# A change to a kernel

A Trainium2 kernel in raw Bass. Each change is traced through the code before it is run; then its result is given, and at the end why.

## The inputs

From the reference program:

~~~python
D_MODEL = 1024
BATCH = 1
SEQ = 512
DEPTH = 1
GRID_W = 64
CTX_LEN = 256
HEAD_DIM = 64
ATTN_Q_HEADS = 8
ATTN_KV_HEADS = 2
ATTN_GROUP = ATTN_Q_HEADS // ATTN_KV_HEADS
WINDOW = 128
ATTN_BLOCK = 128
ROPE_BASE = 10000.0
DN_HEADS = 8
DN_HEAD_DIM = 64
CONV_W = 3
CHUNK = 64
N_DIR = 2
D_FF = 4 * D_MODEL
EPS = 1e-6
NEG_INF = -1e30
ATTN_WIDTH = ATTN_Q_HEADS * HEAD_DIM
KV_WIDTH = ATTN_KV_HEADS * HEAD_DIM
DN_WIDTH = DN_HEADS * DN_HEAD_DIM
IN_SPLITS = (ATTN_WIDTH, KV_WIDTH, KV_WIDTH, DN_WIDTH, DN_WIDTH, DN_WIDTH, DN_WIDTH,
             N_DIR * DN_HEADS, N_DIR * DN_HEADS, D_MODEL, D_MODEL)
IN_WIDTH = 4 * DN_WIDTH + ATTN_WIDTH + 2 * KV_WIDTH + 2 * N_DIR * DN_HEADS + 2 * D_MODEL
DEPTH_2 = 2
POOL_WIDTH = 512
POOL_WINDOWS = (2, 4, 8, 16)
POOL_GROUPS = len(POOL_WINDOWS)
POOL_GC = POOL_WIDTH // POOL_GROUPS
N_HEADS = 4
V_DIM = 2 * HEAD_DIM
QK_WIDTH = N_HEADS * 2 * HEAD_DIM
ATTN_WIDTH_2 = N_HEADS * V_DIM
MIX_WIDTH = POOL_WIDTH + ATTN_WIDTH_2
def setup_inputs(seed=0):
    out = dict(first_inputs(seed))
    for name, value in second_inputs(seed + 1).items():
        if name != "x":
            out[name + "_2"] = value
    return out
def setup_inputs(seed=0):
    import zlib
    import numpy as np
    out = dict(_drawn_inputs(seed))
    spreads = {}
    factors = {'ctx': 3.89,
     'g_norm1': 2.672,
     'q_norm_g': 8.0,
     'k_norm_g': 8.0,
     'attn_sink': 8.0,
     'dn_norm_g': 5.29,
     'g_mix_2': 7.854,
     'g_mlp_2': 4.124,
     'lam_q2_2': 5.594,
     'g_subln_2': 22.165}
    for name, (base, spread) in spreads.items():
        noise = np.random.default_rng([zlib.crc32(name.encode()), seed]).standard_normal(out[name].shape)
        drawn = base * np.exp(spread * noise) if base else spread * noise
        out[name] = __import__('jax').numpy.asarray(drawn.astype(out[name].dtype))
    for name, factor in factors.items():
        out[name] = (out[name] * factor).astype(out[name].dtype)
    return out
~~~

## The kernel

This version passes the check below. Parts that the changes do not touch are left out, as marked.

~~~python
from contextlib import ExitStack
from itertools import cycle
import numpy as np
import concourse.bass as bass
from concourse import mybir
F32 = mybir.dt.float32
F32R = mybir.dt.float32r
BF16 = mybir.dt.bfloat16
ALU = mybir.AluOpType
ACT = mybir.ActivationFunctionType
AXX = mybir.AxisListType.X
P = 128
KT = 8
T = 512
TC = 256
# ... lines 16 to 23 left out
CONSTS2 = (("perm2", 128), ("edge", 64))
CW = sum(w for _, w in CONSTS)
# ... lines 26 to 32 stand in the diff
    at, out = 0, {}
    for n, w in fields:
# ... lines 35 to 37 left out
class Sig:
    def __init__(self, handle):
        self.handle, self.n, self.at, self.counting = handle, 0, {}, True
    def __call__(self, name=None, by=1):
        self.n += by
        self.at[name] = self.n
        return self.handle, by
    def also(self, name):
        self.at[name] = self.n
# ... lines 47 to 55 left out
        self.views, self.by, self.at = views, by, {}
# ... lines 57 to 66 left out
        self.at[name] = b
# ... lines 68 to 73 left out
def build(nc, I, out):
    ctx = ExitStack()
    with ctx:
        sigs = []
        def sig(name):
            sigs.append(Sig(ctx.enter_context(nc.semaphore(name))))
            return sigs[-1]
        hi, lo = sig("piece_hi"), sig("piece_lo")
        acc = sig("tensor_done")
        act, dve, pool = sig("scalar_done"), sig("vector_done"), sig("gpsimd_done")
# ... lines 84 to 90 stand in the diff
        ws = sb("ws", [P, WSN, 2, 1024], F32R)
        hh = sb("hh", [P, 2, KT, T], F32R)
        xT = sb("xT", [P, KT, T])
        cst = sb("cst", [P, CW])
        mods = sb("mods", [P, 3, 48, 2])
        par1 = sb("par1", [P, PW1])
        par2 = sb("par2", [P, 2, PW2])
# ... lines 98 to 102 left out
        REST = 18432
# ... lines 104 to 108 left out
        ar, = region([("ar", [P, REST], F32)])
        hc1, = region([("hc1", [P, 2, KT, TC], F32R)])
        gg, yy = region([("gg", [P, 2, KT, T], F32R), ("yy", [P, 2, KT, T], F32R)])
        ctx2, hc2, ar2 = region([("ctx2", [P, KT, TC], F32), ("hc2", [P, 2, KT, TC], F32R),
                                 ("ar2", [P, REST - 6144], F32)])
        _, _, g2, gc2 = region([("pad_a", [P, KT, TC], F32), ("pad_b", [P, 2, KT, TC], F32R),
# ... lines 115 to 125 left out
        def Q(name):
            a, w = po[name]
            return par1[:, a:a + w]
        def Q2(name, layer):
            a, w = po2[name]
            return par2[:, layer, a:a + w]
# ... lines 132 to 135 left out
        def of(tile, at=0, sl=slice(None)):
# ... lines 137 to 144 left out
        def place(name):
# ... lines 146 to 150 left out
            before = [x for x in loads if x[1] == k]
            return k, before[-1][0] if before else None
        def comes(name, src, w):
            k, before = place(name)
            loads.append((name, k, src, w, before))
            return k
# ... lines 157 to 162 left out
        def hold(name):
            k, before = place(name)
            slots["held"][name] = k
            loads.append((name, k, None, 0, before))
            return raw[:, k, :]
# ... lines 168 to 177 stand in the diff
            dense(f"w1{i}", I["w_1"][i])
# ... lines 179 to 189 stand in the diff
        for i in range(1, 8):
            dense(f"mg{i}", I["w_mg"][i], cols=384)
        for i in range(2):
            dense(f"out{i}", I["w_out"][i])
# ... lines 194 to 204 left out
        def in_blocks(l, w):
# ... lines 206 to 211 left out
            b = comes(f"{tag}b", w[1], 4096)
            columns(f"{tag}b", b, [(0, (l, "q", 1)), (1, (l, "k", 2)), (2, (l, "q", 2)), (3, (l, "k", 3))])
            soft2[l] = hold(f"att{l}")
            c = comes(f"{tag}c", w[2], 4096)
# ... lines 216 to 228 stand in the diff
        for n, x in enumerate(pieces):
            first.setdefault(x[0], n)
        final = {x[0]: n for n, x in enumerate(pieces)}
        def w_of(n):
            _, _, _, pk, pc = pieces[n]
            return [ws[:, n % WSN, h, 0:pk * pc].rearrange("p (k c) -> p k c", k=pk) for h in range(2)]
        def sync_loads(e):
            for name, k, src, w, before in loads:
# ... lines 237 to 243 stand in the diff
        def split_hi(e, upto):
            while done["hi"] <= min(upto, len(pieces) - 1):
# ... lines 246 to 251 left out
        def split_lo(e, upto):
            while done["lo"] <= min(upto, len(pieces) - 1):
# ... lines 254 to 257 left out
                e.tensor_tensor(l, pieces[n][2], h.bitcast(F32), ALU.subtract).then_inc(*lo(n))
# ... lines 259 to 298 left out
                engine=mybir.EngineType.Activation, ins=[], outs=[]))
        mod = mods[:, 0, :, :]
# ... lines 301 to 329 stand in the diff
            for k in range(KT):
                g = (k % 4) * 32
                m = e.matmul(ps["ada", i][g:g + 32, :], c32[:, k, :], wv[:, k, :], start=k < 4, stop=k >= 4)
            m.then_inc(*acc(("ada", i)))
        def pe_ada_t(e, i):
            e.wait_ge(*act["ada", i])
            if i == 0:
                e.wait_ge(*come["ident"]["in"])
            for t in ps.take(("adaT", i)):
                e.wait_ge(*t)
            for m in range(4):
                sl = slice(m * 128, m * 128 + 128)
                t = e.transpose(ps["adaT", i][:, sl], ada_row[:, sl], C("ident"))
            t.then_inc(*acc(("adaT", i)))
        def act_ada(e, i):
            e.wait_ge(*acc["ada", i])
            if i:
# ... lines 347 to 355 stand in the diff
            e.wait_ge(*dve.prev())
            e.tensor_tensor(o, o, bias.rearrange("p (m o) -> p m o", o=1).to_broadcast([P, 4, 2]), ALU.add).then_inc(
                *dve(("mod", i)))
        def dve_gain(e, o, m, part_, j, g):
            e.scalar_tensor_tensor(o, m[:, part_ * 8:part_ * 8 + 8, j], 1.0, g, ALU.add, ALU.mult).then_inc(*dve())
# ... lines 361 to 364 left out
        def dve_square_sum(e, tag, k, bufs):
# ... lines 366 to 368 left out
            e.tensor_tensor(bufs[0], bufs[0], bufs[1], ALU.add).then_inc(*dve((tag, "sum", k)))
# ... lines 370 to 376 left out
        def act_root(e, name, o, src, scale):
            e.activation(o, src, ACT.Ln, scale=scale, bias=eps[0:o.shape[0], :]).then_inc(*act(name))
            e.wait_ge(*act.prev())
            e.activation(o, o, ACT.Exp, scale=-0.5).then_inc(*act((name, "root")))
# ... lines 381 to 388 left out
        def act_norm(e, tag, bv, dst, bufs):
            for k in range(KT):
                e.wait_ge(*dve[tag, "y", k])
                e.activation(dst[:, 0, k, :], bufs[k % 4], ACT.Identity, bias=bv(k)).then_inc(*act((tag, "hi", k)))
        def dve_norm(e, tag, x, r, av, bv, dst, bufs, stats=None):
            e.wait_ge(*act[stats or tag, "rs"])
            e.wait_ge(*dve.prev())
            for k in range(KT + 2):
# ... lines 397 to 401 left out
                if k >= 2:
                    e.wait_ge(*act[tag, "hi", k - 2])
                    e.scalar_tensor_tensor(dst[:, 1, k - 2, :], bufs[(k - 2) % 4], bv(k - 2),
                                           dst[:, 0, k - 2, :].bitcast(F32), ALU.add, ALU.subtract).then_inc(
                        *dve((tag, k - 2)))
        def act_head(e, name, dst, src, s, square, waits=()):
            e.wait_ge(*acc[name])
            for t in waits:
# ... lines 410 to 432 left out
        def dve_head_turn(e, name, n, dst, tables, r):
# ... lines 434 to 438 left out
            e.tensor_tensor(dst, dst, r, ALU.add).then_inc(*dve((name, "end")))
# ... lines 440 to 443 left out
        A1, A1c, A2, A2c = (mvec[:, 8 * i:8 * i + 8] for i in range(4))
# ... lines 445 to 452 left out
        sh1 = lambda j: lambda k: mod[:, k, j:j + 1]
        gain1, gain1c = lambda k: col(A1, k), lambda k: col(A1c, k)
        def pool_start(e):
            e.dma_start(par1[:, :], I["par1"]).then_inc(*come["par1"]("in", 16))
            e.dma_start(C("ident"), I["consts"][:, 0:128]).then_inc(*come["ident"]("in", 16))
# ... lines 458 to 464 stand in the diff
            e.dma_start(cs1, I["rope1"]).then_inc(*come["cs1"]("in", 16))
        first_squares = {"x1": (T, bufs_x), "c1": (TC, [ar[:, 9216 + i * 256:9472 + i * 256] for i in range(4)])}
        def act_first_squares(e, ks):
            for k in ks:
                if k > 3:
                    e.wait_ge(*acc["x1", "st", k - 4])
                e.activation(bufs_x[k % 4], xT[:, k, :], ACT.Square).then_inc(*act(("x1", "sq", k)))
        def dve_first_squares(e):
            e.wait_ge(*come["cx"]["in"])
# ... lines 474 to 488 left out
        def tensor_in(e):
# ... lines 490 to 498 left out
            pe_ada_t(e, 2)
            pe_first_sums(e, "c1", dve, range(8))
            pe_ada_t(e, 3)
# ... lines 502 to 508 stand in the diff
            act_first_squares(e, range(4))
# ... lines 510 to 516 left out
            e.wait_ge(*dve["a1"])
            act_norm(e, "x1", sh1(0), hh, bufs_x)
# ... lines 519 to 525 stand in the diff
                dve_ada(e, i)
            e.wait_ge(*dve["mod", 3])
            dve_gain(e, A1, mod, 1, 0, Q("gn1"))
            dve_gain(e, A1c, mod, 1, 1, Q("gn1"))
            dve.also("a1")
# ... lines 531 to 534 left out
            e.wait_ge(*come["cst"]["in"])
# ... lines 536 to 542 left out
        def tensor_qkv(e):
# ... lines 544 to 554 left out
            e.wait_ge(*come["cs1"]["in"])
# ... lines 556 to 573 left out
        def pe_conv(e, i):
            _, n, m, j, t, tc = convs[i]
            pe_tile(e, 7 + i, streams(n, m, tc is not None))
        def act_conv(e, n, m, j, k, dst):
# ... lines 578 to 580 left out
            e.activation(dst, ps[n, m, k][:, 0:dst.shape[1]], ACT.Identity, scale=w[:, 12 + j:13 + j]).then_inc(
                *act(("conv", n, m, k)))
        def dve_conv(e, n, m, j, k, dst):
            w, src, c = Q("convw"), ps[n, m, k], dst.shape[1]
            e.wait_ge(*act["conv", n, m, k])
            e.scalar_tensor_tensor(dst[:, 1:c], src[:, 0:c - 1], w[:, j:j + 1], dst[:, 1:c], ALU.mult,
                                   ALU.add).then_inc(*dve())
            e.wait_ge(*dve.prev())
            e.scalar_tensor_tensor(dst[:, 0:c - 1], src[:, 1:c], w[:, 24 + j:25 + j], dst[:, 0:c - 1], ALU.mult,
                                   ALU.add).then_inc(*dve((n, m, k)))
# ... lines 591 to 629 left out
        def act_conv_tile(e, i):
            _, n, m, j, t, tc = convs[i]
# ... lines 632 to 666 left out
        def dve_conv_tile(e, i):
            _, n, m, j, t, tc = convs[i]
# ... lines 669 to 688 left out
        def flow(f):
            i, g = flows[f]
            _, n, m, j, t, tc = convs[i]
# ... lines 692 to 745 left out
        def pe_attention_out(e, i, half):
            qb, t4, _ = items[i]
# ... lines 748 to 762 left out
        def pe_flow_part(e, f, k, banks):
            i, g = flows[f]
            n, m, _, _, dst = flow(f)
# ... lines 766 to 819 left out
        def act_silu(e, f):
            n, m, _, g, dst = flow(f)
# ... lines 822 to 827 left out
        def dve_silu(e, f):
            n, m, _, g, dst = flow(f)
# ... lines 830 to 960 left out
        def pe_tokens(e, i):
            src, srcc, _, n2 = turned[i]
# ... lines 963 to 1025 left out
        def vector_unit(e):
# ... lines 1027 to 1033 left out
            for i, f in enumerate(unit):
                if i + 2 < len(unit):
                    dve_unit_square(e, i + 2)
                n, _, _, _, x = flow(f)
# ... lines 1038 to 1077 left out
                                 stop=True)
            m.then_inc(*acc(name))
# ... lines 1080 to 1086 stand in the diff
                pe_delta(e, s, ph, d)
                a = ada_turn(i)
                if a is not None:
# ... lines 1090 to 1096 stand in the diff
            kt_, at = (kT, n * 64) if n < 8 else (kTc, (n - 8) * 64)
            def kf(x, sl):
# ... lines 1099 to 1111 left out
            elif ph == 2:
                e.wait_ge(*dve["A", s, d])
# ... lines 1114 to 1147 left out
        def vector_delta(e):
            meet(e, dve, "tokens")
            for i, (s, ph, d) in enumerate(turns):
                dve_delta(e, s, ph, d)
                a = ada_turn(i)
# ... lines 1153 to 1162 stand in the diff
            A, X, Xt, V, IT, E, Kt, R, U, T2, Vb, S, D = mine(d)
            latent = s >= 4
# ... lines 1165 to 1167 left out
            elif ph == 1:
                e.wait_ge(*acc["g", s, d])
                e.tensor_tensor(D, rowb(Gc, s, d), head4(("g", s, d)), ALU.subtract).then_inc(*dve(("g", s, d)))
                e.wait_ge(*dve.prev())
                e.tensor_tensor(E, D, both(mst[:, d:d + 1, :]), ALU.add).then_inc(*dve(("E", s, d)))
                if latent:
                    if s > 4:
                        e.wait_ge(*acc["io", s - 1, d])
                    e.tensor_tensor(IT, both(mic[:, d:d + 1, :]), D, ALU.subtract).then_inc(*dve(("ITa", s, d)))
                e.wait_ge(*act["E", s, d])
                e.wait_ge(*acc["kk", s, d])
                e.tensor_tensor(A, E, head4(("kk", s, d)), ALU.mult).then_inc(*dve(("kk", s, d)))
                e.wait_ge(*dve.prev())
                e.tensor_tensor(A, A, rowb(bet, s, d), ALU.mult).then_inc(*dve(("A", s, d)))
            elif ph == 2:
# ... lines 1183 to 1189 left out
                e.tensor_tensor(Xt, i64b, V, ALU.subtract).then_inc(*dve(("Xt", s, d, 0)))
            elif 3 <= ph < 13:
# ... lines 1192 to 1195 left out
                else:
                    e.wait_ge(*acc["z", s, d, l])
                    e.tensor_tensor(Xt, Xt, head4(("z", s, d, l)), ALU.subtract).then_inc(*dve(("z", s, d, l)))
                    dve.also(("Xt", s, d, l))
                    if l < 5:
                        e.wait_ge(*acc["z2", s, d, l])
                        e.tensor_tensor(X, X, head4(("z2", s, d, l)), ALU.subtract).then_inc(*dve(("z2", s, d, l)))
            elif ph == 13:
# ... lines 1204 to 1207 left out
                e.tensor_tensor(R, Vb, R, ALU.subtract).then_inc(*dve(("R", s, d)))
# ... lines 1209 to 1216 left out
            elif ph == 15:
                e.wait_ge(*acc["d", s, d])
                e.wait_ge(*dve["Sg", s, d])
                e.tensor_tensor(S, S, head4(("d", s, d)), ALU.add).then_inc(*dve(("d", s, d)))
                if latent:
                    e.wait_ge(*acc["io", s, d])
                    e.tensor_tensor(T2, T2, head4(("io", s, d)), ALU.add).then_inc(*dve(("io", s, d)))
        def scalar_delta(e):
            meet(e, act, "tokens")
            for i, (s, ph, d) in enumerate(turns):
                A, X, Xt, V, IT, E, Kt, R, U, T2, Vb, S, D = mine(d)
                if ph == 1:
                    e.wait_ge(*dve["E", s, d])
                    e.activation(heads(E), heads(E), ACT.Exp).then_inc(*act(("E", s, d)))
                    if s >= 4:
                        e.wait_ge(*dve["ITa", s, d])
                        e.activation(heads(IT), heads(IT), ACT.Exp).then_inc(*act(("IT", s, d)))
                elif ph == 14:
                    e.wait_ge(*acc["u", s, d])
                    e.activation(heads(U), ps["u", s, d][:, 0:256], ACT.Copy).then_inc(*act(("u", s, d)))
# ... lines 1237 to 1244 stand in the diff
            before = load_before["scr"]
            e.wait_ge(*(lo[final[before]] if before in final else acc[before]))
            e.memset(sS.rearrange("p x v -> p (x v)"), 0.0).then_inc(*pool("S"))
            for s, ph, d in turns:
                A, X, Xt, V, IT, E, Kt, R, U, T2, Vb, S, D = mine(d)
# ... lines 1250 to 1257 left out
                elif ph == 2:
                    e.wait_ge(*dve["A", s, d])
                    e.tensor_tensor(X, A, both(lv[:, 0:1, :]), ALU.mult).then_inc(*pool())
                    e.wait_ge(*pool.prev())
                    e.tensor_tensor(X, i64b, X, ALU.subtract).then_inc(*pool(("X", s, d)))
                elif ph == 15 and s >= 4:
# ... lines 1264 to 1266 left out
                    else:
                        e.wait_ge(*pool["o", 11 - s + 4, 1 - d])
                        e.tensor_tensor(oacc[:, n, :, :], oacc[:, n, :, :], T2, ALU.add).then_inc(*pool(("o", s, d)))
            meet(e, pool, "delta")
            e.dma_start(cst[:, CW - CW2:CW], I["consts2"]).then_inc(*come["cst2"]("in", 16))
# ... lines 1272 to 1301 left out
        def scalar_merge(e):
# ... lines 1303 to 1306 left out
            for m in range(4):
# ... lines 1308 to 1310 left out
                e.activation(gg[:, 0, m, :], ya[:, m, :], ACT.Copy).then_inc(*act(("gga", m)))
# ... lines 1312 to 1325 left out
        def vector_merge(e):
# ... lines 1327 to 1333 left out
            for m in range(4):
# ... lines 1335 to 1338 left out
                e.tensor_tensor(gg[:, 1, m, :], ya[:, m, :], gg[:, 0, m, :].bitcast(F32), ALU.subtract).then_inc(
                    *dve(("gga", m)))
            for r in range(4):
                e.wait_ge(*acc["yd", r])
                e.wait_ge(*dve["dz", r])
                e.scalar_tensor_tensor(yd[:, r, :], ps["yd", r], Q("dng"), sz[:, r, :], ALU.mult, ALU.mult).then_inc(
                    *dve(("yd", r)))
                e.wait_ge(*act["ggd", r])
                e.tensor_tensor(gg[:, 1, 4 + r, :], yd[:, r, :], gg[:, 0, 4 + r, :].bitcast(F32),
                                ALU.subtract).then_inc(*dve(("ggd", r)))
            for mt in range(8):
# ... lines 1350 to 1357 left out
                e.tensor_tensor(sq[:, 0, :], sq[:, 0, :], sq[:, 1, :], ALU.add).then_inc(*dve(("u", mt)))
                e.wait_ge(*act["yy", mt])
                e.tensor_tensor(yy[:, 1, mt, :], sq[:, 0, :], yy[:, 0, mt, :].bitcast(F32), ALU.subtract).then_inc(
                    *dve(("yy", mt)))
        SQX = [sq[:, i, :] for i in range(2)]
        SQC = [rs[:, 0:TC], rs[:, TC:T]]
        def dve_residual(e, name, x, mt, w, gain):
            e.wait_ge(*acc[name])
            e.scalar_tensor_tensor(x[:, mt, 0:w], ps[name][:, 0:w], gain, x[:, mt, 0:w], ALU.mult, ALU.add).then_inc(
# ... lines 1367 to 1374 left out
        def scalar_out1(e):
            for m in range(8):
# ... lines 1377 to 1380 left out
                act_square(e, "x2", m, xT[:, m, :], SQX)
        def vector_out1(e):
            for m in range(8):
                split_lo(e, first["out0"] + m + 2)
# ... lines 1385 to 1391 stand in the diff
                for j, h, hid, x, w, bufs, bank in rows_:
                    n = start("u", 0)
                    pe_tiles(e, [n, n + 1], [(tag, "u", 0, m, j) for m in range(2)], of(h), w, by_feature, ready[j])
                for m in range(2):
                    acc.also(("used", start("u", 0) + m))
                for q in range(4):
# ... lines 1398 to 1402 left out
                    for m in range(8):
                        pe_tile(e, start("d", q) + m,
                                [((tag, "d", q, m, j), of(hid), w, (tag, "hid", q, j) if m == 0 else None)
                                 for j, h, hid, x, w, bufs, bank in rows_])
                        if q == 2 and m == 7:
                            ps.use = range(8 - len(rows_))
                for j, h, hid, x, w, bufs, bank in rows_:
# ... lines 1410 to 1417 stand in the diff
                            e.wait_ge(*acc[tag, "u", q, m, j])
                            i = (8 * q + m) * len(rows_) + j
                            if i > 1:
                                e.wait_ge(*dve[tag, "r", i - 1])
                            e.activation(r, ps[tag, "u", q, m, j][:, 0:w], ACT.Relu).then_inc(
                                *act((tag, "u", q, m, j)))
                            e.wait_ge(*dve[tag, "r2", i])
                            e.activation(hid[:, 0, m, :], r, ACT.Copy).then_inc(*act((tag, "hid", q, j, m)))
                    for m in range(8):
                        split_hi(e, start("d", q) + m + 2)
                        if q == 3:
                            for j, h, hid, x, w, bufs, bank in rows_:
# ... lines 1430 to 1437 stand in the diff
                            i = (8 * q + m) * len(rows_) + j
                            e.wait_ge(*act[tag, "u", q, m, j])
                            e.tensor_tensor(r, r, r, ALU.mult).then_inc(*dve((tag, "r2", i)))
                            e.wait_ge(*act[tag, "hid", q, j, m])
                            e.tensor_tensor(hid[:, 1, m, :], r, hid[:, 0, m, :].bitcast(F32), ALU.subtract).then_inc(
# ... lines 1443 to 1448 stand in the diff
                                e.wait_ge(*dve[tag, "d", q - 1, m, j])
                            dve_residual(e, (tag, "d", q, m, j), x, m, w, gate_col(md, 5, m, j))
                            if q == 3 and 0 < m < KT - 1:
                                dve_square_sum(e, (tag, "s", j), m, bufs)
            return tensor, scalar, vector
# ... lines 1454 to 1460 stand in the diff
        def scalar_mlp0(e):
            act_rms(e, "x2", T, rs[:, :])
            act_norm(e, "x2", shift2(mod, 0), hh, bufs_2)
            mlp0[1](e, "x2")
# ... lines 1465 to 1467 left out
        def second(l):
            last = l == 1
            md = mods[:, 1 + l, :, :]
# ... lines 1471 to 1485 left out
            before = ("m0" if l == 0 else "m1")
# ... lines 1487 to 1491 left out
            jobs = [(kind, qb, t4) for t4 in range(4) for kind in range(1 if last else 2) for qb in range(2 if kind else 4)]
# ... lines 1493 to 1496 left out
            streams_of = lambda name: range(2 if name == "k" or not last else 1)
            flows = [(name, m, j) for name, m in (("k", 2), ("q", 2), ("k", 3), ("q", 3), ("u", 2), ("u", 1), ("u", 0))
                     for j in streams_of(name)]
# ... lines 1500 to 1506 stand in the diff
                for t in ps.take((l, "lam")):
                    e.wait_ge(*t)
                e.wait_ge(*dve[l, "lam"])
                e.matmul(ps[l, "lam"][:, 0:2], ones[:, :], l2, start=True, stop=True).then_inc(*acc((l, "lam")))
            def scalar_head(e):
                split_hi(e, tile_piece[l, "u", 3] + 2)
                if l:
                    e.wait_ge(*acc[(before, "s", 0), "st"])
# ... lines 1515 to 1517 left out
                e.wait_ge(*acc[l, "lam"])
                e.activation(l2, ps[l, "lam"][:, 0:2], ACT.Exp).then_inc(*act((l, "lam")))
                act_norm(e, tx, shift(0), hh, bufs_x2)
                if l == 0:
                    e.wait_ge(*dve[tx, KT - 1])
                    e.wait_ge(*come["cx2"]["in"])
# ... lines 1524 to 1527 left out
            def vector_head(e):
                split_lo(e, tile_piece[l, "u", 3] + 2)
# ... lines 1530 to 1541 stand in the diff
                e.tensor_tensor(nlam, mi[:, 3:4], mi[:, 2:3], ALU.subtract).then_inc(*dve())
                e.wait_ge(*dve.prev())
                e.tensor_scalar(nlam, nlam, -lam_init, None, ALU.add).then_inc(*dve((l, "nlam")))
                dve_norm(e, tx, xT, rs[:, :], lambda k: col(A1, k), shift(0), hh, bufs_x2, xs)
# ... lines 1546 to 1549 left out
            def gpsimd_head(e):
                if l == 0:
                    for s in (acc, act, dve):
                        e.wait_ge(*s["mlp0"])
                    e.dma_start(ctx2[:, :, :], I["ctxT2"]).then_inc(*come["cx2"]("in", 16))
                meet(e, pool, (l, "before"))
                e.wait_ge(*dve[l, "gains"])
                e.dma_start(rope, I["rope2"]).then_inc(*come["rope"](l, 16))
                e.dma_start(wpl, I["w_pool"][l]).then_inc(*come["wpl"](l, 16))
# ... lines 1559 to 1563 left out
            U = [3, 2, 1, 0]
            def pe_turn(e, name, m):
                if (name, m) == ("k", 0):
                    e.wait_ge(*come["cst2"]["in"])
                pe_head_turn(e, (l, name, m, 0), T, rope_dst(name, m), "perm2", act[l, name, m, 0])
            def tensor_in2(e):
# ... lines 1570 to 1603 left out
                e.wait_ge(*come["wpl"][l])
# ... lines 1605 to 1916 left out
            def act_soft2(e, i, p):
                n = cols_of(i)
                nm0, su0, nm1, su1, _, _ = small2(i)
# ... lines 1920 to 1924 left out
                e.activation((e_buf[i % 2], e_second)[p][:, 0:n], ps.two((l, "s2", i, p))[:, 0:n], ACT.Exp,
                             bias=(nm0, nm1)[p], accum_out=(su0, su1)[p]).then_inc(*act((l, "s2", i, p)))
# ... lines 1927 to 1946 left out
            def act_head_root2(e, t4, kind):
                e.wait_ge(*acc[l, "n2", t4, kind])
                e.activation(squares[kind], ps[l, "n2", t4, kind][:, 0:(T, TC)[kind]], ACT.Ln,
                             scale=1.0 / 128).then_inc(*act((l, "n2", t4, kind)))
# ... lines 1951 to 1991 left out
            def dve_weights2(e, i):
                kind, qb, t4 = jobs[i]
                n = cols_of(i)
                _, su0, _, su1, rc, ratio = small2(i)
# ... lines 1996 to 2080 left out
            def scalar_mlp(e):
# ... lines 2082 to 2088 left out
                up_down[1](e, (l, "mx", out_rows[-1][0]))
            def vector_mlp(e):
                for j, h, hid, x, w, bufs, bank in out_rows:
                    dve_norm(e, (l, "mx", j), x, r_out[j], gains[j], shift2(md, j), h, bufs_m[j], (l, "so", j))
# ... lines 2093 to 2098 stand in the diff
                    [gpsimd_head, gpsimd_in2, gpsimd_mlp])
        second_block = [second(0), second(1)]
# ... lines 2101 to 2105 left out
                e.scalar_tensor_tensor(xT[:, k, :], xT[:, k, :], Q2("gfin", 0)[:, k:k + 1], rs[:, :], ALU.mult,
                                       ALU.mult).then_inc(*dve("out"))
        def sync_out(e):
            e.wait_ge(*dve["end"])
            e.dma_start(out, xT[:, :, :]).then_inc(*come["out"]("out", 16))
            e.wait_ge(*come["out"]["out"])
# ... lines 2112 to 2130 left out
        def vector_program(e):
# ... lines 2132 to 2140 left out
            dve.also("end")
        def gpsimd_program(e):
# ... lines 2143 to 2148 stand in the diff
        def sync_program(e):
            sync_loads(e)
# ... lines 2151 to 2162 left out
        with nc.Block() as block:
            @block.tensor
            def _(e):
                tensor_program(e)
            @block.vector
            def _(e):
                vector_program(e)
            @block.scalar
            def _(e):
                scalar_program(e)
            @block.gpsimd
            def _(e):
                gpsimd_program(e)
            @block.sync
            def _(e):
# ... lines 2178 to 2218 left out
    return small, np.concatenate([np.asarray(c[n], np.float32) for n, _ in CONSTS2], 1), ropes[0], ropes[1]
def kernel(**inputs):
# ... lines 2221 to 2223 left out
    def tiles(w, cols=512):
        k, n = w.shape
        return np.ascontiguousarray(w.reshape(k // P, P, n // cols, cols).transpose(2, 1, 0, 3)).reshape(
            n // cols, P, -1)
    def fm(a):
        return np.ascontiguousarray(a.T.reshape(KT, P, -1).transpose(1, 0, 2))
    def vec(v):
        return v.reshape(-1, P).T
    A = {}
# ... lines 2233 to 2246 left out
    A["w_ada"] = tiles(x["w_ada"][0])
# ... lines 2248 to 2250 left out
    def rows(v, at=0):
# ... lines 2252 to 2254 left out
    def cvecs(c, cc):
        return np.stack([vec(c), vec(cc)], 2).reshape(P, 16)
    A["par1"] = np.concatenate([
# ... lines 2258 to 2260 left out
        np.concatenate([vec(x["conv_w"][0][t]) for t in range(3)], 1),
        rows(x["a_log"][0].reshape(-1)), rows(x["dt_bias"][0].reshape(-1)),
        np.tile(x["dn_norm_g"][0], 2)[:, None]], 1)
    par2, pools = [], []
# ... lines 2265 to 2280 stand in the diff
    for name, a in A.items():
        a = np.ascontiguousarray(a)
        arrays[f"in_{name}"] = a
        I[name] = nc.dram_tensor(f"in_{name}", a.shape, F32, kind="ExternalInput").ap()
# ... lines 2285 to 2288 left out
~~~

## The check

Each version is built for the chip and then run in the instruction-level simulator with its race detector on. The run must end, and the outputs must be finite and agree with the reference within bounds. A version can fail by a data race, a semaphore race, a deadlock, NaN or inf, wrong values, a read of memory that it has not written, or a refusal by the build. The simulator fills memory that was never written with NaN and refuses most reads of bytes that still belong to an earlier tile. The race detector takes semaphore waits and drains, with what follows from them, as order. Queue order serves between TensorE's matmuls and transposes, except in the row-tile case below; on another engine it does not order a compute instruction's write after an earlier compute instruction's read, whatever the distance. It also counts as data races, when nothing orders them, two engines on one PSUM bank and 32-partition quadrant, reads included; two matmuls from different row tiles of one tiling mode into one bank and quadrant; and two Pool instructions in which different Q7 cores both read or both write the same 16 partitions, the cores being counted from each operand's start partition. A wait on an engine's compute instruction covers its earlier compute instructions. Most reads of SBUF or PSUM bytes last written under another tensor's name are refused, padding included.

## Change 1, to the kernel above

~~~diff
--- before.py
+++ after.py
@@ -26,7 +26,7 @@
 CW2 = sum(w for _, w in CONSTS2)
 PAR1 = (("c", 16), ("bada", 48), ("gn1", 8), ("gn2", 8), ("qg", 1), ("kg", 1), ("sink", 8), ("convw", 36),
         ("alog", 1), ("dtb", 1), ("dng", 1))
-PAR2 = (("c", 16), ("bada", 48), ("gmix", 8), ("gmlp", 8), ("spool", 4), ("gsub", 1), ("lam", 4), ("gfin", 8))
+PAR2 = (("bada", 48), ("gmix", 8), ("gmlp", 8), ("spool", 4), ("gsub", 1), ("lam", 4), ("gfin", 8))
 PW1 = sum(w for _, w in PAR1)
 PW2 = sum(w for _, w in PAR2)
 def offsets(fields):
@@ -84,7 +84,8 @@
         RAWN, WSN = 3, 3
         raw_in = [sig(f"raw_in{k}") for k in range(RAWN)]
         come = {n: sig(f"in_{n}") for n in ("par1", "ident", "x", "cx", "cst", "par2", "cs1", "cst2", "cx2", "rope", "wpl",
-                                            "out")}
+                                            "cb", "out")}
+        wada_in = [sig(f"wada_in{k}") for k in range(2)]
         def sb(name, shape, dt=F32, stack=ctx):
             return stack.enter_context(nc.sbuf_tensor(name, shape, dt))
         raw = sb("raw", [P, RAWN, 4096])
@@ -168,10 +169,9 @@
         def let_go(name):
             del slots["held"][name]
         UNIT_ADA = 6
-        adas = [(I["w_ada"], b, 0) for b in range(12)] + [(I["w_ada2_0"], b, 1) for b in range(12)] \
-            + [(I["w_ada2_1"], b, 2) for b in range(12)]
+        NADA = 12
         for i in range(4):
-            comes(("ada", i), adas[i][0][adas[i][1]], 4096)
+            comes(("ada", i), I["w_ada"][i], 4096)
         dense("kv", I["w_kv"], cols=256)
         dense("ab", I["w_ab"], cols=48, pc=48)
         for i in range(4):
@@ -179,11 +179,11 @@
             if i == 0:
                 att = hold("att")
         for i in range(4, 4 + UNIT_ADA):
-            comes(("ada", i), adas[i][0][adas[i][1]], 4096)
+            comes(("ada", i), I["w_ada"][i], 4096)
         let_go("att")
         scr = hold("scr")
-        for i in range(4 + UNIT_ADA, 36):
-            comes(("ada", i), adas[i][0][adas[i][1]], 4096)
+        for i in range(4 + UNIT_ADA, NADA):
+            comes(("ada", i), I["w_ada"][i], 4096)
         dense("dz", I["w_1"][4])
         dense("mg0", I["w_mg"][0], cols=384)
         let_go("scr")
@@ -216,13 +216,18 @@
             columns(f"{tag}c", c, [(0, (l, "q", 3)), (1, (l, "u", 2)), (2, (l, "u", 1)), (3, (l, "u", 0))])
         mlp_blocks("m0", I["w_mlp1"], I["w_mlp2"])
         slot2, soft2 = [None, None], [None, None]
+        ada_slot = None
         for l in range(2):
             in_blocks(l, I[f"w_in2_{l}"])
             dense(f"o{l}0", I[f"w_out2_{l}"][0])
             let_go(f"att{l}")
             let_go(f"mix{l}")
             dense(f"o{l}1", I[f"w_out2_{l}"][1])
+            if l == 0:
+                ada_slot = hold("ada_slot")
             mlp_blocks(f"m{l + 1}", I[f"w_m1_{l}"], I[f"w_m2_{l}"])
+            if l == 0:
+                let_go("ada_slot")
         load_slot = {x[0]: x[1] for x in loads}
         load_before = {x[0]: x[4] for x in loads}
         first = {}
@@ -237,7 +242,7 @@
                 if before in final:
                     e.wait_ge(*lo[final[before]])
                 elif before is not None:
-                    e.wait_ge(*(dve if before in ("mix0", "mix1") else acc)[before])
+                    e.wait_ge(*(dve if before in ("mix0", "mix1", "ada_slot") else acc)[before])
                 if src is not None:
                     e.dma_start(raw[:, k, 0:w], src).then_inc(*raw_in[k](name, 16))
         done = {"hi": 0, "lo": 0}
@@ -301,29 +306,37 @@
         c32 = ar[:, 16128:16384].rearrange("p (k j) -> p k j", j=32)
         cu = mvec[:, 40:56].rearrange("p (k j) -> p k j", j=2)
         ada_row = ar[:, 12288:12800]
-        def cvec(c):
-            return (Q("c") if c == 0 else Q2("c", 0)).rearrange("p (k j) -> p k j", j=2)
-        def act_c(e, c):
-            e.wait_ge(*come["par2" if c else "par1"]["in"])
-            if c:
-                e.wait_ge(*dve["c32", 0])
-            e.activation(cu, cvec(c), ACT.Abs).then_inc(*act())
+        cvec = Q("c").rearrange("p (k j) -> p k j", j=2)
+        def act_silu_c(e, tag, c, u, waits):
+            for t in waits:
+                e.wait_ge(*t)
+            e.activation(u, c, ACT.Abs).then_inc(*act())
+            yield
             e.wait_ge(*act.prev())
-            e.activation(cu, cu, ACT.Exp, scale=-1.0).then_inc(*act())
+            e.activation(u, u, ACT.Exp, scale=-1.0).then_inc(*act())
+            yield
             e.wait_ge(*act.prev())
-            e.activation(cu, cu, ACT.Ln, bias=1.0).then_inc(*act(("cu1", c)))
-            e.wait_ge(*dve["cu2", c])
-            e.activation(cu, cu, ACT.Exp).then_inc(*act(("cu3", c)))
-        def dve_c(e, c):
-            e.wait_ge(*come["par2" if c else "par1"]["in"])
-            e.wait_ge(*act["cu1", c])
-            e.scalar_tensor_tensor(cu, cvec(c), 0.0, cu, ALU.min, ALU.subtract).then_inc(*dve(("cu2", c)))
-            e.wait_ge(*act["cu3", c])
-            e.wait_ge(*(acc["ada", 11] if c else pool["c32", 0]))
-            e.tensor_tensor(c32[:, :, 0:2], cvec(c), cu, ALU.mult).then_inc(*dve(("c32", c)))
+            e.activation(u, u, ACT.Ln, bias=1.0).then_inc(*act((tag, "u1")))
+            yield
+            e.wait_ge(*dve[tag, "u2"])
+            e.activation(u, u, ACT.Exp).then_inc(*act((tag, "u3")))
+        def dve_silu_c(e, tag, c, u, o, waits):
+            for t in waits:
+                e.wait_ge(*t)
+            e.wait_ge(*act[tag, "u1"])
+            e.scalar_tensor_tensor(u, c, 0.0, u, ALU.min, ALU.subtract).then_inc(*dve((tag, "u2")))
+            yield
+            e.wait_ge(*act[tag, "u3"])
+            e.tensor_tensor(o, c, u, ALU.mult).then_inc(*dve(tag))
+        def act_c(e):
+            for _ in act_silu_c(e, "c32", cvec, cu, [come["par1"]["in"]]):
+                pass
+        def dve_c(e):
+            for _ in dve_silu_c(e, "c32", cvec, cu, c32[:, :, 0:2], [come["par1"]["in"], pool["c32"]]):
+                pass
         def pe_ada(e, i):
             e.wait_ge(*raw_in[load_slot["ada", i]]["ada", i])
-            e.wait_ge(*dve["c32", 0 if i < 12 else 1])
+            e.wait_ge(*dve["c32"])
             for t in ps.take(("ada", i)):
                 e.wait_ge(*t)
             wv = raw[:, load_slot["ada", i], :].rearrange("p (k c) -> p k c", k=KT)
@@ -347,9 +360,8 @@
                 e.wait_ge(*acc["adaT", i - 1])
             e.activation(ada_row, ps["ada", i], ACT.Copy).then_inc(*act(("ada", i)))
         def dve_ada(e, i):
-            _, blk, l = adas[i]
-            o = mods[:, l, 4 * blk:4 * blk + 4, :]
-            bias = (Q2("bada", l - 1) if l else Q("bada"))[:, 4 * blk:4 * blk + 4]
+            o = mod[:, 4 * i:4 * i + 4, :]
+            bias = Q("bada")[:, 4 * i:4 * i + 4]
             e.wait_ge(*acc["adaT", i])
             e.reduce_sum(o, ps["adaT", i].rearrange("p (m g j) -> p m j g", m=4, g=4)[:, :, 0:2, :], AXX).then_inc(
                 *dve(("adaT", i)))
@@ -458,7 +470,7 @@
             e.dma_start(xT[:, :, :], I["xT"]).then_inc(*come["x"]("in", 16))
             e.memset(ones[:, :], 1.0).then_inc(*pool("ones"))
             e.memset(mi[:, 0:1], EPS).then_inc(*pool("eps"))
-            e.memset(c32.rearrange("p k j -> p (k j)"), 0.0).then_inc(*pool(("c32", 0)))
+            e.memset(c32.rearrange("p k j -> p (k j)"), 0.0).then_inc(*pool("c32"))
             e.dma_start(cx, I["ctxT"]).then_inc(*come["cx"]("in", 16))
             e.dma_start(cst[:, 128:CW], I["consts"][:, 128:CW]).then_inc(*come["cst"]("in", 16))
             e.dma_start(par2[:, :, :], I["par2"]).then_inc(*come["par2"]("in", 16))
@@ -502,7 +514,7 @@
             e.wait_ge(*come["cst"]["in"])
         def scalar_in(e):
             table(e, SET_EXP_LN)
-            act_c(e, 0)
+            act_c(e)
             act_ada(e, 0)
             e.wait_ge(*pool["eps"])
             e.wait_ge(*come["x"]["in"])
@@ -519,7 +531,7 @@
             split_hi(e, 2)
             act_norm(e, "c1", sh1(1), hc1, bufs_c)
         def vector_in(e):
-            dve_c(e, 0)
+            dve_c(e)
             dve_ada(e, 0)
             dve_first_squares(e)
             for i in range(1, 4):
@@ -1080,7 +1092,7 @@
         def comp(tb):
             return lambda x, sl: tb[sl, x, :]
         def ada_turn(i):
-            return 4 + UNIT_ADA + i // 8 if i % 8 == 7 and i // 8 < 32 - UNIT_ADA else None
+            return 4 + UNIT_ADA + i // 8 if i % 8 == 7 and i // 8 < NADA - 4 - UNIT_ADA else None
         def tensor_delta(e):
             meet(e, acc, "tokens")
             for i, (s, ph, d) in enumerate(turns):
@@ -1090,7 +1102,7 @@
                     if a > 4 + UNIT_ADA:
                         pe_ada_t(e, a - 1)
                     pe_ada(e, a)
-            pe_ada_t(e, 35)
+            pe_ada_t(e, NADA - 1)
         def pe_delta(e, s, ph, d):
             A, X, Xt, V, IT, E, Kt, R, U, T2, Vb, S, D = mine(d)
             n, latent = chunk_of(s, d), s >= 4
@@ -1153,10 +1165,8 @@
                 if a is not None:
                     if a > 4 + UNIT_ADA:
                         dve_ada(e, a - 1)
-                    if a == 11:
-                        dve_c(e, 1)
             split_lo(e, first["dz"] + 2)
-            dve_ada(e, 35)
+            dve_ada(e, NADA - 1)
             e.wait_ge(*dve["mod", 11])
             dve_gain(e, A2, mod, 4, 0, Q("gn2"))
         def dve_delta(e, s, ph, d):
@@ -1237,8 +1247,6 @@
                 a = ada_turn(i)
                 if a is not None:
                     act_ada(e, a)
-                    if a == 11:
-                        act_c(e, 1)
             split_hi(e, first["dz"] + 2)
         def gpsimd_delta(e):
             meet(e, pool, "tokens")
@@ -1385,7 +1393,46 @@
                 dve_residual(e, ("out", m), xT, m, T, gate_col(mod, 2, m, 0))
                 if 0 < m < KT - 1:
                     dve_square_sum(e, "x2", m, SQX)
-        def mlp_streams(tag, md, rows_):
+        def modulation(l, at, n, at_weights, tiles_a_load):
+            cb = at[:, 0:2048]
+            u = at[:, 2048:4096]
+            junk = at[:, 2048:3072]
+            w = [at_weights[:, i * tiles_a_load * 1024:(i + 1) * tiles_a_load * 1024].rearrange(
+                "p (t f) -> p t f", t=tiles_a_load) for i in range(n)]
+            jobs = [(t, j) for t in range(48) for j in range(2 if l == 0 or t < 16 else 1)]
+            last_of = {t // tiles_a_load: (t, j) for t, j in jobs}
+            START, STOP = 9, 60
+            tag = ("silu_c", l)
+            def gpsimd(e):
+                e.dma_start(cb, I["c2"]).then_inc(*come["cb"](l, 16))
+                e.wait_ge(*dve[tag])
+                for i in range(48 // tiles_a_load):
+                    if i >= n:
+                        e.wait_ge(*dve["modulated", l, last_of[i - n]])
+                    e.dma_start(w[i % n], I["w_ada2"][l][:, i * tiles_a_load:(i + 1) * tiles_a_load, :]).then_inc(
+                        *wada_in[i % n]((l, i), 16))
+            def scalar(e):
+                return act_silu_c(e, tag, cb, u, [come["cb"][l]])
+            def vector(e):
+                for _ in range(3):
+                    yield
+                for _ in dve_silu_c(e, tag, cb, u, cb, [come["cb"][l]]):
+                    yield
+                for piece in range(5, 64):
+                    yield
+                    for n_, (t, j) in enumerate(jobs):
+                        if START + n_ * (STOP - START) // len(jobs) == piece:
+                            i = t // tiles_a_load
+                            e.wait_ge(*wada_in[i % n][l, i])
+                            e.wait_ge(*dve["modulated", l, jobs[n_ - 1]] if n_ else dve[tag])
+                            e.tensor_tensor_reduce(junk, w[i % n][:, t % tiles_a_load, :], cb[:, j * 1024:j * 1024 + 1024],
+                                                   1.0, Q2("bada", l)[:, t:t + 1], ALU.mult, ALU.add,
+                                                   mods[:, 1 + l, t, j:j + 1]).then_inc(*dve(("modulated", l, (t, j))))
+                dve.also(("mods", l))
+                if l:
+                    dve.also("ada_slot")
+            return gpsimd, scalar, vector
+        def mlp_streams(tag, md, rows_, aside=None):
             def start(way, q):
                 return first[f"{tag}{way}{2 * q}"]
             def tensor(e, ready):
@@ -1410,8 +1457,10 @@
                     pe_stat(e, (tag, "s", j), w, bufs, (bank,))
             def scalar(e, norm):
                 e.wait_ge(*dve[norm, KT - 1])
+                beside = aside[1](e) if aside else iter(())
                 for q in range(4):
                     for m in range(8):
+                        next(beside, None)
                         split_hi(e, start("u", q) + m + 2)
                         for j, h, hid, x, w, bufs, bank in rows_:
                             r = sq[:, (m + j) % 2, 0:w]
@@ -1430,8 +1479,10 @@
                                 e.wait_ge(*dve[tag, "d", q, m, j])
                                 act_square(e, (tag, "s", j), m, x[:, m, 0:w], bufs)
             def vector(e):
+                beside = aside[2](e) if aside else iter(())
                 for q in range(4):
                     for m in range(8):
+                        next(beside, None)
                         split_lo(e, start("u", q) + m + 2)
                         for j, h, hid, x, w, bufs, bank in rows_:
                             r = sq[:, (m + j) % 2, 0:w]
@@ -1443,6 +1494,7 @@
                                 *dve(((tag, "hid", q, j), m)))
                             dve.also((tag, "r", i))
                     for m in range(8):
+                        next(beside, None)
                         split_lo(e, start("d", q) + m + 2)
                         for j, h, hid, x, w, bufs, bank in rows_:
                             if q:
@@ -1454,7 +1506,12 @@
         gain2 = lambda k: col(A2, k)
         shift2 = lambda md, j: lambda k: md[:, 24 + k, j:j + 1]
         bufs_2 = mod_bufs(T, ar[:, 8192:9216])
-        mlp0 = mlp_streams("m0", mod, [(0, hh, gg, xT, T, SQX, 7)])
+        mod_l0 = modulation(0, ar[:, 9216:13312], 2, ar[:, 13312:17408], 2)
+        mod_l1 = modulation(1, ada_slot, 1, ada_slot[:, 3072:4096], 1)
+        mlp0 = mlp_streams("m0", mod, [(0, hh, gg, xT, T, SQX, 7)], mod_l0)
+        def gpsimd_mlp0(e):
+            e.wait_ge(*acc["out", 7])
+            mod_l0[0](e)
         def tensor_mlp0(e):
             ps.use = range(8)
             mlp0[0](e, ["x2"])
@@ -1500,7 +1557,7 @@
             out_rows = [(0, hh, None, xT, T, SQX, 7)] + ([] if last else [(1, hc2, None, ctx2, TC, SQC, 6)])
             bufs_m = mod_bufs(T, ar2[:, 9216:10240]), mod_bufs(TC, ar2[:, 9216:10240])
             rows_ = [(0, hh, g2, xT, T, SQX, 7)] + ([] if last else [(1, hc2, gc2, ctx2, TC, SQC, 6)])
-            up_down = mlp_streams(f"m{l + 1}", md, rows_)
+            up_down = mlp_streams(f"m{l + 1}", md, rows_, None if last else mod_l1)
             def tensor_head(e):
                 ps.use = range(8)
                 meet(e, acc, (l, "before"))
@@ -1530,12 +1587,12 @@
                 meet(e, dve, (l, "before"))
                 lv_ = Q2("lam", l).rearrange("p (i q) -> p i q", i=2)
                 e.tensor_tensor(l2, lv_[:, :, 0], lv_[:, :, 1], ALU.mult).then_inc(*dve((l, "lam")))
-                if l == 0:
-                    e.wait_ge(*dve["mod", 35])
+                e.wait_ge(*dve["mods", l])
                 dve_gain(e, A1, md, 1, 0, Q2("gmix", l))
                 dve_gain(e, A1c, md, 1, 1, Q2("gmix", l))
                 dve_gain(e, A2, md, 4, 0, Q2("gmlp", l))
-                dve_gain(e, A2c, md, 4, 1, Q2("gmlp", l))
+                if not last:
+                    dve_gain(e, A2c, md, 4, 1, Q2("gmlp", l))
                 dve.also((l, "gains"))
                 e.tensor_scalar(gs, Q2("gsub", l), 1.0 - lam_init, None, ALU.mult).then_inc(*dve((l, "gs")))
                 e.wait_ge(*act[l, "lam"])
@@ -2093,6 +2150,9 @@
                 up_down[2](e)
             def gpsimd_mlp(e):
                 meet(e, pool, (l, "attention"))
+                if l == 0:
+                    e.wait_ge(*acc[load_before["ada_slot"]])
+                    mod_l1[0](e)
             return ([tensor_head, tensor_in2, tensor_attention2, tensor_out2, tensor_mlp],
                     [scalar_head, scalar_in2, scalar_attention2, scalar_out2, scalar_mlp],
                     [vector_head, vector_in2, vector_attention2, vector_out2, vector_mlp],
@@ -2143,6 +2203,7 @@
             pool_start(e)
             meet(e, pool, "unit")
             gpsimd_delta(e)
+            gpsimd_mlp0(e)
             for stages in second_block:
                 for stage in stages[3]:
                     stage(e)
@@ -2265,16 +2326,17 @@
     for l in range(2):
         lam = np.concatenate([rows(x[n][l]) for n in ("lam_q1_2", "lam_k1_2", "lam_q2_2", "lam_k2_2")], 1)
         par2.append(np.concatenate([
-            cvecs(x["c_2"][0], x["c_ctx_2"]), vec(x["b_ada_2"][l]), vec(x["g_mix_2"][l]), vec(x["g_mlp_2"][l]),
+            vec(x["b_ada_2"][l]), vec(x["g_mix_2"][l]), vec(x["g_mlp_2"][l]),
             vec(x["s_pool_2"][l]), x["g_subln_2"][l][:, None], lam,
             vec(x["g_final_2"])], 1))
-        A[f"w_ada2_{l}"] = tiles(x["w_ada_2"][l])
         names = "u3 k0 q0 k1 q1 k2 q2 k3 q3 u2 u1 u0 v0 v1 v2 v3".split()
         cols = [x["w_in_2"][l][:, "uqkv".index(n[0]) * 512 + int(n[1]) * P:][:, :P] for n in names]
         A[f"w_in2_{l}"] = tiles(np.concatenate(cols, 1))
         A[f"w_out2_{l}"] = tiles(x["w_out_2"][l])
         A[f"w_m1_{l}"], A[f"w_m2_{l}"] = mlp_tiles(x["w_mlp1_2"][l], x["w_mlp2_2"][l])
     A["par2"] = np.stack(par2, 1)
+    A["w_ada2"] = x["w_ada_2"].reshape(2, 1024, 48, P).transpose(0, 3, 2, 1)
+    A["c2"] = np.broadcast_to(np.concatenate([x["c_2"][0], x["c_ctx_2"]])[None], (P, 2048))
     A["w_pool"] = np.ascontiguousarray(x["w_pool_2"].transpose(0, 2, 1, 3))
     nc = bacc.Bacc("TRN2", target_bir_lowering=False, num_devices=1)
     arrays, I = {}, {}
~~~

### Trace

1. The diff in order:
- PAR2 loses "c", so PW2 falls by 16.
- New signals: come["cb"] and wada_in[0..1].
- ada loads shrink from 36 to NADA = 12.
- hold("ada_slot") takes one of three raw slots while the m1 loads are listed.
- sync_loads releases that slot on dve["ada_slot"].
- The silu of c becomes a pair of generators; dve_ada writes mod only.
- The delta phase ends at NADA - 1.
- modulation() computes mods[:, 1+l] on Vector, with DMAs from Pool, beside mlp0 and m1.
- mlp_streams steps the side generators.
- gpsimd_mlp0 and gpsimd_mlp start the loads; vector_head waits on dve["mods", l]; the l = 1 A2c gain is dropped.
- The host side adds w_ada2 and c2.

2. Delta turns: `i // 8 < NADA - 4 - UNIT_ADA` is i // 8 < 2, so a = 10 at i = 7 and a = 11 at i = 15. Loop transposes cover a = 10, and `pe_ada_t(e, NADA - 1)` covers 11. dve_ada matches, so dve["mod", 11] exists. The removed second c32 fill leaves one fill, ordered after pool["c32"]. This closes.

3. Values: w_ada_2 reshaped (2, 1024, 48, 128) and transposed gives [l, p, t, f], so partition p of tile t holds the weights of output 128t + p. cb repeats c and the context c on every partition in natural order. min(c,0) - ln(1+exp(-|c|)), then Exp, then times c, is silu. The multiply-and-add reduction starts at the bias column and lands in mods[:, 1+l, t, j], the layout the gains read. For l = 1, j = 1 runs for t < 16, which are the parts used for A1c and the first shift; A2c for it is no longer read. No wrong value shows here.

4. Memory for l = 0: cb is ar[9216:11264], u is ar[11264:13312], and the weights are ar[13312:17408] as two buffers of 2048. gg and yy total 16384 words. If region() overlays ar, yy is released by acc["out", 7], on which Pool waits first. bufs_2 ends at 9216. Weight loads wait for dve[tag], and later ones for the last job on the buffer (i - 2). junk overwrites u only after dve[tag], which comes after u's last read. Closed for the printed views; region() itself is left out.

5. Memory for l = 1: ada_slot[0:2048] is cb, junk is 2048:3072 and w is 3072:4096, both inside u. The first w load waits for dve[tag], and the next for the preceding tile's last job. Pool first waits `acc[load_before["ada_slot"]]`; whether that name is one acc records rests on place(), lines 146 to 150, left out.

6. Generator count for Vector: next() is called 8 + 8 times for each of 4 q, so 64 calls. Calls 1 to 3 return from the three yields. Call 4 makes u2. Call 5 finishes silu and stops at piece 5's yield. Call p + 1 runs piece p's jobs. With 64 jobs, the last falls on 9 + 63*51//64 = 59, so it is issued on call 60. The loop ends only on call 64, where piece 63 finishes, and there `dve.also("ada_slot")` runs. Scalar's generator needs four of its 32 calls; u2 at Vector's call 4 meets Scalar's wait at its own call 4. No cycle there.

7. What number does dve["ada_slot"] hold? `also` stores `self.n`, the count at that moment. Call 64 is q = 3, d loop, m = 7. Hence the number includes every Vector increment through m = 6 of that loop, with m = 6's dve_residual, not just the last job at call 60.

8. Who needs the slot before that? In the d loop, after next(), Vector runs `split_lo(e, start("d", q) + m + 2)`, inclusive. One q has eight d pieces, start to start + 7. At q = 3, m = 6 the bound is start + 8, which is the first piece after m1, from in_blocks(1). split_lo subtracts the hi part of that piece from its raw data, so it needs that load to have landed. Scalar's `split_hi(e, start("d", q) + m + 2)` asks for it at the same m.

9. Which raw slot takes that load? RAWN = 3. After hold("ada_slot"), m1 places its loads in the other two slots. Names run u0..u7 and d0..d7 (start uses 2q, with two loads of four pieces per q): 16 loads, eight per slot if alternating. let_go("ada_slot") comes next. Under rotation, with ada_slot at k, the loads go k+1, k+2, ..., the sixteenth at k+2, and the next entry is k. Choosing the least recently filled slot also gives k. If a hold("mix1") came first into k, sync_loads would still wait, since the wait on `before` precedes the `src is not None` test. The rule itself is in omitted lines.

10. Following the chain with slot k: SP waits dve["ada_slot"], a count past m = 6's residual. Vector at m = 6 sits in split_lo for piece start + 8, before that residual. The piece waits on the load, and the load on SP. Scalar's split_hi waits on the same load. Nothing else increments dve, so the circle closes. The jobs reading the slot finished at call 60, but the recorded count is later than they need.

11. Does dve["mods", l] have the same trouble? It is read in vector_head, after the loop on the same engine, with no earlier consumer. mlp0 holds no raw slot, so its side work does not cycle.

12. Weighing: values, overlays and generator phases close as far as printed. The release of ada_slot is recorded four calls after the last job and past a prefetch needing the slot. Under either natural slot rule it stops on every schedule. The doubt is place(), not shown. The forecast is that the run hangs near the end of m1.

Verdict before the run: it deadlocks (chance of passing: 27 in 100).

### Result

The version deadlocked.

~~~text
DeadlockException: Deadlock detected!
simulate(): machine quiescent with 14 timeline(s) still parked — deadlock:
  Core 0: ACT waits for SP, SP waits for DVE, DVE waits for ACT.
  Core 0: ACT is stuck at I-26923 (EventSemaphore, just before kernel.py:256): raw_in0 (Sem106) is 272 and must be >= 288. SP I-28372 (DMACopy, kernel.py:247) would add 16, but SP is stuck at it; 8 more instructions would add to it.
  Core 0: SP is stuck at I-28372 (DMACopy, kernel.py:247): vector_done (Sem104) is 1937 and must be >= 1941. DVE I-23369 (TensorScalarPtr, kernel.py:1374) would add 1, but comes 2 instructions after I-23366, where DVE is stuck; 350 more instructions would add to it.
  Core 0: DVE is stuck at I-23366 (TensorTensor, kernel.py:263): piece_hi (Sem100) is 207 and must be >= 208. ACT I-26924 (Activation, kernel.py:256) would add 1, but comes 1 instruction after I-26923, where ACT is stuck; 87 more instructions would add to it.
  Core 0: PE is stuck at I-15541 (Matmult, kernel.py:386): vector_done (Sem104) is 1937 and must be >= 1939. DVE I-23369 (TensorScalarPtr, kernel.py:1374) would add 1, but comes 2 instructions after I-23366, where DVE is stuck; 350 more instructions would add to it.
  Core 0: PL is stuck at I-28220 (EventSemaphore, just before kernel.py:1614): tensor_done (Sem102) is 1150 and must be >= 1152. PE I-15543
~~~

## Trying a fix

Step 10 found it. SP holds the next load for 1941, the count of dve["ada_slot"]; Vector stands at 1937 in split_lo, needing piece_hi 208, and Scalar needs raw_in0 288 from SP. The name must be recorded at call 60, when the jobs end.

~~~diff
--- before.py
+++ after.py
@@ -1419,5 +1419,5 @@
                 for _ in dve_silu_c(e, tag, cb, u, cb, [come["cb"][l]]):
                     yield
-                for piece in range(5, 64):
+                for piece in range(5, STOP):
                     yield
                     for n_, (t, j) in enumerate(jobs):
~~~

Pieces now end at 59, which holds the last job for both 96 and 64 jobs, so both names are recorded on call 60. That is m = 3 of the last d loop, where the prefetch reaches only start + 5, still inside m1. No instruction moves, and later next() calls return None. The risk left is a hidden fault in the second layer, whose code is partly left out, or in the modulation values, not yet compared. Chance of passing: 85 in 100.

The patched version passed the check.

The run confirms the cause: with both names recorded on call 60, the ring does not form and the outputs agree (the patched version was not run on a chip). It cures the fault: no job moves, every read of the slot is still covered by the count, and no overlap is given up. The bound relies on the last job of either layer falling in piece 59, before `STOP`.

## Why change 1 failed

`dve.also(...)` stores the current count `self.n`, so a release recorded later than the last use also demands every update issued in between. When one of those updates stands behind a prefetch that needs the released buffer, the wait can never be met.

Before the change no slot was held through m1, and the modulation of both layers was finished in the delta phase.

The rule comes from the code and the message. The Trainium skill's page on debugging hangs lists unsatisfiable semaphore waits as a cause, so a chip would hang too (not run).

The trace in hindsight. The trace's forecast was right, and so was the try's. Steps 6, 7, 8 and 10 decided it: the call count, the value that `also` stores, the prefetch at m = 6, and the ring through SP, Scalar and Vector.

Step 9 rested on left-out slot placement lines and a guess at the rule; the message settles that a raw_in0 load needs the late vector_done value. Step 5's doubt, whether `load_before["ada_slot"]` is a name that `acc` records, also rested on left-out lines; the run got beyond that lookup, and the patched version keeps it. Step 4's overlay of `region()` stays unprinted; the patched version has the same views and passed.

To carry over. When a buffer's release is recorded as a counter value later than the buffer's last use, as at the end of a generator stepped beside other work, check which increments fall between the last use and the record, and whether any of them sits behind a wait that needs that buffer to be released.
